# A change to a kernel

A Trainium2 kernel in Tile. Each change is traced through the code before it is run; then its result is given, and at the end why.

## The inputs

From the reference program:

~~~python
D_MODEL = 1024
BATCH = 1
SEQ = 256
DEPTH = 2
N_A = DEPTH // 2
N_B = DEPTH - N_A
CONV_W = 3
N_HEADS = 8
HEAD_DIM = D_MODEL // N_HEADS
BLOCK = 256
TOPK = 3
Q_CHUNK = 32
ROT_DIM = HEAD_DIM // 4
ROPE_THETA = 500000.0
MEM_LEN = 256
MEM_HEADS = 4
MEM_HEAD_DIM = D_MODEL // MEM_HEADS
D_FF = ((8 * D_MODEL + 3 * 256 - 1) // (3 * 256)) * 256
EPS = 1e-6
kernel_name = "yoco_shortconv_moba_hybrid"
_drawn_inputs = setup_inputs
def setup_inputs(seed: int = 0) -> dict:
    key = jax.random.key(seed)
    ks = jax.random.split(key, 24)
    f32 = jnp.float32
    def w(k, shape, fan_in):
        return jax.random.normal(k, shape, f32) * (fan_in ** -0.5)
    def gain(k, shape):
        return 1.0 + 0.02 * jax.random.normal(k, shape, f32)
    x = jax.random.normal(ks[0], (BATCH, SEQ, D_MODEL), f32)
    mem = jax.random.normal(ks[1], (BATCH, MEM_LEN, D_MODEL), f32)
    offset = jax.random.randint(ks[2], (BATCH, 1), 0, 8192, dtype=jnp.int32)
    positions = offset + jnp.arange(SEQ, dtype=jnp.int32)[None, :]
    return {
        "x": x,
        "mem": mem,
        "positions": positions,
        "norm_mix": gain(ks[3], (DEPTH, D_MODEL)),
        "norm_mem": gain(ks[4], (DEPTH, D_MODEL)),
        "norm_memkv": gain(ks[5], (DEPTH, D_MODEL)),
        "norm_ffn": gain(ks[6], (DEPTH, D_MODEL)),
        "norm_final": gain(ks[7], (D_MODEL,)),
        "conv_w_in": w(ks[8], (N_A, D_MODEL, 3 * D_MODEL), D_MODEL),
        "conv_w": w(ks[9], (N_A, CONV_W, D_MODEL), CONV_W),
        "conv_w_out": w(ks[10], (N_A, D_MODEL, D_MODEL), D_MODEL),
        "kv_norm": gain(ks[11], (D_MODEL,)),
        "w_kv": w(ks[12], (D_MODEL, 2 * D_MODEL), D_MODEL),
        "moba_w_q": w(ks[13], (N_B, D_MODEL, D_MODEL), D_MODEL),
        "moba_w_o": w(ks[14], (N_B, D_MODEL, D_MODEL), D_MODEL),
        "mem_w_q": w(ks[15], (DEPTH, D_MODEL, D_MODEL), D_MODEL),
        "mem_w_kv": w(ks[16], (DEPTH, D_MODEL, 2 * D_MODEL), D_MODEL),
        "mem_w_o": w(ks[17], (DEPTH, D_MODEL, D_MODEL), D_MODEL),
        "ffn_w_gu": w(ks[18], (DEPTH, D_MODEL, 2 * D_FF), D_MODEL),
        "ffn_w_down": w(ks[19], (DEPTH, D_FF, D_MODEL), D_FF),
    }
def setup_inputs(seed=0):
    import zlib
    import numpy as np
    out = dict(_drawn_inputs(seed))
    spreads = {}
    factors = {'norm_mem': 8.0, 'norm_memkv': 8.0, 'norm_ffn': 3.506, 'norm_final': 2.867, 'kv_norm': 8.0}
    for name, (base, spread) in spreads.items():
        noise = np.random.default_rng([zlib.crc32(name.encode()), seed]).standard_normal(out[name].shape)
        drawn = base * np.exp(spread * noise) if base else spread * noise
        out[name] = __import__('jax').numpy.asarray(drawn.astype(out[name].dtype))
    for name, factor in factors.items():
        out[name] = (out[name] * factor).astype(out[name].dtype)
    return out
~~~

## The kernel

This version passes the check below. Parts that the changes do not touch are left out, as marked.

~~~python
import math
from contextlib import ExitStack
import numpy as np
import concourse.bass as bass
import concourse.tile as tile
from concourse import mybir
from concourse._compat import with_exitstack
from concourse.masks import make_identity
F32 = mybir.dt.float32
F32R = mybir.dt.float32r
BF16 = mybir.dt.bfloat16
I32 = mybir.dt.int32
AF = mybir.ActivationFunctionType
OP = mybir.AluOpType
AX = mybir.AxisListType
P = 128
D = 1024
KD = D // P
T = 256
NH = 8
MH = 4
ROT = 32
HR = ROT // 2
DFF = 2816
NP = DFF // 256
EPS = 1e-6
MASKED = -1e30
LAG = 3
ROW_PAIRS = 2
RAWS = 5
WBUFS = 10
HALVES = 8
PAIRS = 4
SLACK = 100
COLD = 4700
HOLD = 300
AMPLE = 2
BANKWISE = 5
class Clock:
    COST = {"act": (50, 0.875), "dve": (67, 1.04), "pool": (460, 0.0)}
    def __init__(self):
        self.free = dict(pe=1300.0, act=0.0, dve=0.0, pool=0.0, dma=0.0)
        self.writes = {}
        self.last = 0.0
        self.table = None
    @property
    def now(self):
        return self.free["pe"]
    @staticmethod
    def span(ap):
        if ap.space == bass.MemoryType.PSUM:
            return ap.tensor.name, 0, 0
        return ap.tensor.name, ap.offset, ap.offset + sum(st * (n - 1) for st, n in ap.ap[1:])
    def ready(self, ap):
        name, a, b = self.span(ap)
        return max((t for c, d, t in self.writes.get(name, ()) if c <= b and a <= d), default=0.0)
    def note(self, engine, ns, outs, ins, latency=140):
        if engine == "pe" and self.now < COLD:
            ns *= 2
        start = max([self.free[engine]] + [self.ready(i) for i in ins])
        self.free[engine] = start + ns
        self.last = start + ns + latency
        for o in outs:
            name, a, b = self.span(o)
            kept = [w for w in self.writes.get(name, ()) if not (a <= w[0] and w[1] <= b)]
            self.writes[name] = kept + [(a, b, self.last)]
class Timed:
    def __init__(self, clock, name, engine):
        self.clock, self.name, self.engine = clock, name, engine
    def __getattr__(self, op):
        call = getattr(self.engine, op)
        def issue(out, *args, **kw):
            extra = [kw[k] for k in ("accum_out",) if kw.get(k) is not None]
            ins = [a for a in list(args) + list(kw.values()) if isinstance(a, bass.AP)]
            fixed, each = self.clock.COST[self.name]
            aps = sum(math.prod(a.shape[1:]) == 1 for a in ins)
            wide = max([math.prod(a.shape[1:]) for a in [out] + ins])
            for func in args:
                if func in (AF.Exp, AF.Silu, AF.Sin) and func != self.clock.table:
                    self.clock.table = func
                    fixed += 1280
            self.clock.note(self.name, fixed + each * wide + 80 * aps, [out] + extra,
                            [a for a in ins if not any(a is e for e in extra)])
            return call(out, *args, **kw)
        return issue
class Side:
    def __init__(self, clock, **free):
        self.clock = clock
        self.open = []
        self.free = {kind: [0.0] * n for kind, n in free.items()}
        self.feed = None
    def start(self, gen):
        item = [0.0, gen, False, False, False]
        self.open.append(item)
        self.step(item, self.clock.last)
        return item
    def step(self, item, last=0.0):
# ... lines 98 to 100 left out
        try:
            self.clock.last = last
            pause = next(item[1])
            item[0] = self.clock.last if pause is None else self.clock.now + pause
            item[4] = pause == 0
        except StopIteration:
            item[2] = True
            self.open.remove(item)
        item[3] = False
    def poll(self):
        for item in sorted(self.open, key=lambda i: i[0]):
            if not item[2] and item[0] <= self.clock.now:
                self.step(item)
        soon = any(self.clock.now <= i[0] <= self.clock.now + HOLD for i in self.open)
        self.feed.pump(soon)
    def others(self, item=None):
        for other in list(self.open):
            if other is not item and not other[2]:
                self.step(other)
    def finish(self, item):
        while not item[2]:
            self.step(item)
            if not item[2] and item[4]:
                self.others(item)
    def hold(self, kind):
        free = self.free[kind]
        while not free or min(free) > self.clock.now:
            yield 0 if not free else min(free) - self.clock.now
        free.remove(min(free))
    def grab(self, kind):
        free = self.free[kind]
        while not free:
            self.others()
        free.remove(min(free))
    def give(self, kind):
        self.free[kind].append(self.clock.last)
class Feed:
    def __init__(self, clock, items, load, high, low):
        self.clock, self.items, self.load, self.high, self.low = clock, items, load, high, low
        self.loaded = self.highs = self.lows = self.taken = self.freed = 0
        self.raw, self.ready = {}, {}
        self.hooks = {}
        self.limit = 5
    def load_to(self, n):
        while self.loaded < min(n, self.limit, len(self.items)):
            for hook in self.hooks.pop(self.loaded, ()):
                hook()
            self.raw[self.loaded] = self.load(self.items[self.loaded])
            self.loaded += 1
    def next_high(self):
        n = self.highs
        assert n - self.freed < WBUFS
        self.clock.free["act"] = max(self.clock.free["act"], self.clock.now)
        self.load_to(n + 1)
        self.ready[n] = self.high(self.items[n], self.raw[n])
        self.highs += 1
    def next_low(self):
        n = self.lows
        self.low(self.items[n], self.raw.pop(n), *self.ready[n])
        self.lows += 1
        self.load_to(self.lows + RAWS)
    def pump(self, soon):
        if soon and sum(it["halves"] for it in self.items[self.taken:self.lows]) >= AMPLE:
            return
        now, free = self.clock.now, self.clock.free
        n = self.lows
        if n < self.highs and free["dve"] <= now + SLACK and self.clock.ready(self.ready[n][0]) <= now + SLACK:
            self.next_low()
        n = self.highs
        if n < self.loaded and n - self.freed < WBUFS and free["act"] <= now + SLACK:
            if self.clock.ready(self.raw[n]) <= now + SLACK:
                self.next_high()
    def split_next(self):
        self.next_high()
        self.next_low()
    def take(self, name):
        n = self.taken
        assert self.items[n]["name"] == name, (name, self.items[n]["name"])
        self.taken += 1
        while self.highs <= n:
            self.next_high()
        while self.lows <= n:
            self.next_low()
        return self.ready.pop(n)
    def free(self, n=1):
        self.freed += n
class Act:
    def __init__(self, side, units):
        self.side, self.units, self.jobs = side, units, {}
    def parts(self, k, c=slice(None)):
        return [self.units[k // 4][:, k % 4, r, c] for r in range(2)]
    def need(self, k, halves=(0, 1)):
        for h in halves:
            for key in ((h, k // 4), (h, ("head", k // 2))):
                for job in self.jobs.pop(key, ()):
                    self.side.finish(job)
    def add_job(self, h, g, job):
        self.jobs.setdefault((h, g), []).append(job)
@with_exitstack
def yoco_kernel(
# ... lines 201 to 205 left out
):
    nc = tc.nc
    inv_freq = [float(np.float32(500000.0 ** (-2.0 * i / ROT))) for i in range(HR)]
    const = ctx.enter_context(tc.tile_pool(name="const", bufs=1))
    raws = ctx.enter_context(tc.tile_pool(name="raws", bufs=RAWS))
    wts = ctx.enter_context(tc.tile_pool(name="wts", bufs=WBUFS))
    acts = ctx.enter_context(tc.tile_pool(name="acts", bufs=8))
    halves = ctx.enter_context(tc.tile_pool(name="halves", bufs=HALVES))
    gains = ctx.enter_context(tc.tile_pool(name="gains", bufs=1))
    small = ctx.enter_context(tc.tile_pool(name="small", bufs=4))
    pairs = ctx.enter_context(tc.tile_pool(name="pairs", bufs=PAIRS))
    feat = ctx.enter_context(tc.tile_pool(name="feat", bufs=2))
    ps_acc = ctx.enter_context(tc.tile_pool(name="ps_acc", bufs=4, space=bass.MemoryType.PSUM))
    ps_gu = ctx.enter_context(tc.tile_pool(name="ps_gu", bufs=2, space=bass.MemoryType.PSUM))
    ps_tp = ctx.enter_context(tc.tile_pool(name="ps_tp", bufs=2, space=bass.MemoryType.PSUM))
    ctx.enter_context(tc.manual_schedule())
    clock = Clock()
    vector, scalar, pool = (Timed(clock, n, e) for n, e in
                            (("dve", nc.vector), ("act", nc.scalar), ("pool", nc.gpsimd)))
    side = Side(clock, tp=2, gu=2, half=HALVES, pair=PAIRS)
    def acc_tile(name):
        return ps_acc.tile([P, 512], F32, tag="acc", name=name)
    def gu_tile(name):
        return ps_gu.tile([P, 2, T], F32, tag="gu", name=name)
    def tp_tile(name):
        return ps_tp.tile([P, 4, P], F32, tag="tp", name=name)
    def half_tile(name, shape=(P, 512)):
        side.grab("half")
        return held_half(name, shape)
    def held_half(name, shape=(P, 512)):
        return halves.tile(list(shape), F32, tag="half", name=name)
    def new_act(name):
        return Act(side, [acts.tile([P, 4, 2, T], F32R, tag="unit", name=f"{name}_{g}") for g in range(2)])
    def unit_f32(name, shape):
        return acts.tile(shape, F32, tag="unit", name=name)
    def tok(h):
        return slice(h * P, (h + 1) * P)
    def bank(b):
        return slice(b * 512, (b + 1) * 512)
    def mm(o, l, r, start, stop, ns):
        nc.tensor.matmul(o, l, r, start=start, stop=stop)
        clock.note("pe", ns, [o], [l, r], 200)
    def transpose(o, i):
        nc.tensor.transpose(o, i, ident[:i.shape[0], :i.shape[0]])
        clock.note("pe", 109, [o], [i], 200)
    def mm3(o, a, b, start, stop):
        ns = 0.4167 * math.prod(b[0].shape[1:]) + 2
        mm(o, a[0], b[1], start, False, ns)
        side.poll()
        mm(o, a[1], b[0], False, False, ns)
        side.poll()
        mm(o, a[0], b[0], False, stop, ns)
    def load(dst, src):
        nc.sync.dma_start(dst, src)
        clock.free["dma"] = max(clock.free["dma"], clock.now + 1100)
        clock.note("dma", 1.43 * math.prod(dst.shape[1:]), [dst], [], 900)
    def row_plan(name, w, c0, gain=None, pieces=1, halves=1):
        return [dict(name=f"{name}_{k}", src=w[k * P:(k + 1) * P, c0:c0 + D], a=1, b=D,
                     gain=None if gain is None else (gain, k), pieces=pieces if k < 2 else 1,
                     halves=halves) for k in range(KD)]
    def col_plan(name, w, c0):
        return [dict(name=f"{name}_{g}", src=w[g * 512:(g + 1) * 512, c0:c0 + T], a=4, b=T, gain=None, pieces=1,
                     halves=2) for g in range(2)]
    def load_chunk(it):
        raw = raws.tile([P, it["a"], it["b"]], F32, tag="raw", name=f"raw_{it['name']}")
        src = it["src"].rearrange("(a p) n -> p a n", p=P)
        n = it["b"] // it["pieces"]
        for i in range(it["pieces"]):
            load(raw[:, :, i * n:(i + 1) * n], src[:, :, i * n:(i + 1) * n])
        return raw
    def split(hi, lo, src):
        scalar.copy(hi, src)
        vector.tensor_sub(lo, src, hi)
    def chunk_pieces(it):
        n = it["b"] // it["pieces"]
        return [slice(i * n, (i + 1) * n) for i in range(it["pieces"])]
    def split_high(it, raw):
        hi = wts.tile([P, it["a"], it["b"]], F32R, tag="hi", name=f"hi_{it['name']}")
        lo = wts.tile([P, it["a"], it["b"]], F32R, tag="lo", name=f"lo_{it['name']}")
        for c in chunk_pieces(it):
            if it["gain"] is None:
                scalar.copy(hi[:, :, c], raw[:, :, c])
            else:
                scalar.activation(hi[:, :, c], raw[:, :, c], AF.Copy, scale=gain_col(*it["gain"]))
        return hi, lo
    def split_low(it, raw, hi, lo):
        for c in chunk_pieces(it):
            if it["gain"] is None:
                vector.tensor_sub(lo[:, :, c], raw[:, :, c], hi[:, :, c])
            else:
                vector.scalar_tensor_tensor(lo[:, :, c], raw[:, :, c], gain_col(*it["gain"]), hi[:, :, c],
                                            op0=OP.mult, op1=OP.subtract)
    def ffn_steps():
        steps, n = [], 0
        for jp in range(NP):
            steps.append(("gu", jp))
            while jp >= ROW_PAIRS and n < min(jp - 2, NP - LAG):
                steps.append(("down", n))
                n += 1
        return steps, list(range(n, NP))
    def ffn_plan(l):
        steps, last = ffn_steps()
        plan = []
        for kind, jp in steps + [("down", jp) for jp in last]:
            if kind == "gu":
                plan += col_plan(f"wg{l}_{jp}", ffn_w_gu[l], jp * T)
                plan += col_plan(f"wu{l}_{jp}", ffn_w_gu[l], DFF + jp * T)
            else:
                for k in (2 * jp, 2 * jp + 1):
                    plan.append(dict(name=f"wd{l}_{k}", src=ffn_w_down[l][k * P:(k + 1) * P, :], a=1, b=D,
                                     gain=None, pieces=1, halves=2))
        return plan
    def q_plan(l):
        return [it for jp in range(4) for it in col_plan(f"mq{l}_{jp}", mem_w_q[l], jp * T)]
    plan = row_plan("memk0", mem_w_kv[0], 0, "memkv0", pieces=2, halves=2)
    for jp in range(4):
        for i, name in ((1, "wc"), (2, "wu"), (0, "wb")):
            plan += col_plan(f"{name}_{jp}", conv_w_in[0], i * D + jp * T)
    plan += row_plan("cout", conv_w_out[0], 0) + row_plan("memv0", mem_w_kv[0], D, "memkv0")
    plan += q_plan(0) + row_plan("mo0", mem_w_o[0], 0) + ffn_plan(0)
    plan += row_plan("k1", w_kv, 0, "kv") + row_plan("q1", moba_w_q[0], 0, "mix1") + row_plan("v1", w_kv, D, "kv")
    plan += row_plan("memk1", mem_w_kv[1], 0, "memkv1", halves=2) + row_plan("o1", moba_w_o[0], 0)
    plan += row_plan("memv1", mem_w_kv[1], D, "memkv1")
    plan += q_plan(1) + row_plan("mo1", mem_w_o[1], 0) + ffn_plan(1)
    feed = side.feed = Feed(clock, plan, load_chunk, split_high, split_low)
    def mm_rows(acc, act, k, h, w, b, start, stop):
        act.need(k, (h,))
        mm3(acc, act.parts(k, tok(h)), [r[:, 0, bank(b)] for r in w], start, stop)
        side.poll()
    def mm_cols(acc, act, w, j):
        for k in range(KD):
            act.need(k)
            x_both = act.units[k // 4][:, k % 4].rearrange("p r t -> p (r t)")
            hi, lo = (r[:, k % 4, j * P:(j + 1) * P] for r in w[k // 4])
            mm(acc.rearrange("p r t -> p (r t)"), hi, x_both, k == 0, False, 0.4167 * 2 * T + 2)
            side.poll()
            mm(acc[:, 0, :], lo, act.parts(k)[0], False, k == KD - 1, 0.4167 * T + 2)
            side.poll()
    def col_sum(acc, t):
        scalar.copy(t, acc[:, 1, :])
        yield
        vector.tensor_add(t, t, acc[:, 0, :])
        yield
    STRAIGHT = [(0, k, b) for k in range(KD) for b in range(2)] + \
        [(1, k, b) for k in range(BANKWISE) for b in range(2)] + \
        [(1, k, b) for b in range(2) for k in range(BANKWISE, KD)]
    LATE = [(0, k, b) for k in range(6) for b in range(2)] + [(1, k, b) for k in range(2) for b in range(2)] + \
        [(0, k, b) for k in (6, 7) for b in range(2)] + \
        [(1, k, b) for k in range(2, BANKWISE) for b in range(2)] + \
        [(1, k, b) for b in range(2) for k in range(BANKWISE, KD)]
    def proj_rows(act, name, done, order=STRAIGHT):
        chunks, accs = {}, {}
        for h, k, b in order:
            if (h, b) not in accs:
                accs[h, b] = acc_tile(f"acc_{name}_{h}_{b}")
            if k not in chunks:
                chunks[k] = feed.take(f"{name}_{k}")
            if h == 1 and b == 1:
                feed.free()
            mm_rows(accs[h, b], act, k, h, chunks[k], b, k == 0, k == KD - 1)
            if k == KD - 1:
                done(h, b, accs[h, b])
    def turn_parts(src, dst, h, g, gain=None):
        yield from side.hold("tp")
        pt = tp_tile("pt_h")
        for i in range(4):
            transpose(pt[:, i, :], src[:, i * P:(i + 1) * P])
        yield
        if gain is not None:
            yield from side.hold("half")
            t = held_half("xg", (P, 4, P))
            g0 = gain_col(gain, 4 * g)
            g4 = bass.AP(tensor=g0.tensor, offset=g0.offset, ap=[g0.ap[0], [1, 4], [0, P]])
            vector.tensor_mul(t, pt, g4)
            side.give("tp")
            yield
            pt = t
        yield from split_steps(dst.units[g][:, :, 0, tok(h)], dst.units[g][:, :, 1, tok(h)], pt,
                               "tp" if gain is None else "half")
    def split_steps(hi, lo, pt, kind="tp"):
        scalar.copy(hi, pt)
        yield
        vector.tensor_sub(lo, pt, hi)
        side.give(kind)
        yield
    def square_half(src, ss, b):
        junk = small.tile([P, 512], BF16, tag="junk", name="junk", bufs=2)
        scalar.activation(junk[:, :src.shape[1]], src, AF.Square, accum_out=ss[:, b:b + 1])
    def rstd_from(ss, rs):
        part = small.tile([P, 1], F32, tag="msp", name="msp")
        vector.tensor_scalar(part, ss[:, 0:1], 1.0 / D, EPS, op0=OP.mult, op1=OP.add)
        ms = small.tile([P, 1], F32, tag="ms", name="ms")
        vector.tensor_scalar(ms, ss[:, 1:2], 1.0 / D, part, op0=OP.mult, op1=OP.add)
        pool.tensor_tensor(rs, ms, neg_half, op=OP.pow)
    def load_gain(vec, name):
        g = gains.tile([P, D], F32, tag="gain", name=name)
        load(g, bass.AP(tensor=vec.tensor, offset=vec.offset, ap=[[0, P], [1, D]]))
        return g
    def keep(dst, acc, scale, b):
        if b == 0:
            scalar.activation(dst, acc, AF.Copy, scale=scale)
        else:
            vector.tensor_scalar(dst, acc, scale, None, op0=OP.mult)
    ident = const.tile([P, P], F32, name="ident")
    make_identity(nc, ident)
    neg_half = const.tile([P, 1], F32, name="neg_half")
    nc.gpsimd.memset(neg_half, -0.5)
    ones = const.tile([P, P], F32, name="ones")
    nc.gpsimd.memset(ones, 1.0)
    m_rs = const.tile([P, 2], F32, name="m_rs")
    m_rsb = const.tile([P, T], F32, name="m_rsb")
    g_cols = const.tile([P, 2, 7 * KD], F32, name="g_cols")
    GAINS = {"memkv0": (0, 0), "memkv1": (0, 1), "mem0": (1, 0), "mem1": (1, 1), "kv": (1, 2), "mix1": (1, 3)}
    def gain_col(name, k):
        t, i = GAINS[name]
        return g_cols[:, t, i * KD + k:i * KD + k + 1]
    def load_mem(h):
        ms = []
        for b in range(2):
            m = half_tile(f"m_{h}_{b}")
            load(m, mem[0, tok(h), bank(b)])
            ms.append(m)
        return ms
    def load_rows(n, vecs, name):
        r = half_tile(name)
        at = 0
        for v in vecs:
            v = v.rearrange("a (j p) -> (a j) p", p=P) if len(v.shape) == 2 else v.rearrange("(j p) -> j p", p=P)
            load(r[at:at + v.shape[0], :P], v)
            at += v.shape[0]
        return r[:at, :P]
    m0, m1 = [None, None], [None, None]
    def load_start(b):
        for h, m in enumerate((m0, m1)):
            m[b] = half_tile(f"m_{h}_{b}")
            load(m[b], mem[0, tok(h), bank(b)])
    load_start(0)
    g_rows0 = load_rows(16, [norm_memkv], "g_rows0")
    mT0 = new_act("mT0")
    feed.load_to(2)
    load_start(1)
    feed.load_to(RAWS)
    warm = acc_tile("warm")
    def warm_up(n):
        for _ in range(n):
            transpose(warm[:, :P], ident)
    warm_up(10)
    def cols_from_rows(t, rows):
        pt = tp_tile("pt_g")
        transpose(pt[:, 0, :rows.shape[0]], rows)
        vector.tensor_copy(g_cols[:, t, :rows.shape[0]], pt[:, 0, :rows.shape[0]])
    def start_transpose(i):
        h, g = divmod(i, 2)
        pt = tp_tile("pt_m")
        for j in range(4):
            transpose(pt[:, j, :], (m0, m1)[h][g][:, j * P:(j + 1) * P])
        return pt
    def start_split(i, pt):
        h, g = divmod(i, 2)
        u = mT0.units[g]
        split(u[:, :, 0, tok(h)], u[:, :, 1, tok(h)], pt)
    pt0 = start_transpose(0)
    cols_ps = acc_tile("cols_ps")
    transpose(cols_ps[:, :16], g_rows0)
    side.give("half")
    vector.tensor_copy(g_cols[:, 0, :16], cols_ps[:, :16])
    start_split(0, pt0)
    start_split(2, start_transpose(2))
    feed.split_next()
    warm_up(6)
    def turn_rest():
        for i in (1, 3):
            while clock.ready(m0[1] if i == 1 else m1[1]) > clock.now:
                yield 100
            yield from turn_parts((m0, m1)[i // 2][1], mT0, i // 2, 1)
# ... lines 481 to 483 left out
    def mem_rstd(ms, h):
        ss = small.tile([P, 2], F32, tag="ss", name="ss")
        for b in range(2):
            square_half(ms[b], ss, b)
        yield
        rstd_from(ss, m_rs[:, h:h + 1])
    def start_rstd():
# ... lines 491 to 495 left out
        for _ in range(4):
            side.give("half")
        yield 3000
        yield from side.hold("tp")
        pb = tp_tile("pb_rs")
        for h in range(2):
            diag = small.tile([P, P], F32, tag="diag", name="diag", bufs=1)
            vector.tensor_scalar(diag, ident, m_rs[:, h:h + 1], None, op0=OP.mult)
            yield
            mm(pb[:, h, :], ones, diag, True, True, 218)
            yield
        vector.tensor_copy(m_rsb, pb[:, :2, :].rearrange("p a b -> p (a b)"))
        side.give("tp")
    rstd_job = side.start(start_rstd())
    def mem_keys(name, mT, wait, ready=None):
        kT = Act(side, [])
        accs = [acc_tile(f"acc_{name}_{b}") for b in range(4)]
        def bank_done(b):
            yield wait[b]
            yield from side.hold("half")
            k_sb = held_half("k_sb", (P, 2, T))
            vector.tensor_mul(k_sb, accs[b].rearrange("p (a t) -> p a t", a=2),
                                 m_rsb[:, None, :].to_broadcast([P, 2, T]))
            yield
            u, j0 = kT.units[b // 2], 2 * (b % 2)
            scalar.copy(u[:, j0:j0 + 2, 0, :], k_sb)
            yield
            vector.tensor_sub(u[:, j0:j0 + 2, 1, :], k_sb, u[:, j0:j0 + 2, 0, :])
            side.give("half")
        def step(k, w, j, passes=((0, 0), (0, 1), (1, 0))):
            acc = accs[j // 2][:, (j % 2) * T:(j % 2 + 1) * T]
            mT.need(k)
            x = mT.parts(k)
            for a, b in passes:
                mm(acc, w[a][:, 0, j * P:(j + 1) * P], x[b], k == a == b == 0 and j % 2 == 0,
                   k == KD - 1 and a == 1 and j % 2 == 1, 0.4167 * T + 2)
                side.poll()
        for k in range(KD - 2):
            w = feed.take(f"{name}_{k}")
            if k == 0:
                for j0 in (0, 4):
                    for one in ((0, 0), (0, 1), (1, 0)):
                        for j in range(j0, j0 + 4):
                            step(k, w, j, (one,))
                feed.free()
                continue
            for j in range(KD):
                if j == KD - 1:
                    feed.free()
                step(k, w, j)
        ws = [feed.take(f"{name}_{k}") for k in (KD - 2, KD - 1)]
        for b in range(4):
            for i in range(2):
                for j in (2 * b, 2 * b + 1):
                    step(KD - 2 + i, ws[i], j)
            if ready is not None:
                side.finish(ready)
            if b % 2 == 0:
                kT.units.append(acts.tile([P, 4, 2, T], F32R, tag="unit", name=f"{name}_u{b // 2}"))
            kT.add_job(b % 2, b // 2, side.start(bank_done(b)))
        feed.free(2)
        return kT
    def mem_values(name, mT):
        vs = [acts.tile([P, 2, D], F32R, tag="unit", name=f"{name}_{h}") for h in range(2)]
        def keep_parts(h, b, acc):
            hi, lo = (vs[h][:, r, bank(b)] for r in range(2))
            scalar.activation(hi, acc, AF.Copy, scale=m_rs[:, h:h + 1])
            yield
            vector.scalar_tensor_tensor(lo, acc, m_rs[:, h:h + 1], hi, op0=OP.mult, op1=OP.subtract)
        jobs = []
        proj_rows(mT, name, lambda h, b, acc: jobs.append(side.start(keep_parts(h, b, acc))))
        return vs, jobs
    x_sb = const.tile([P, 2, D], F32, name="x_sb")
    stats, rstd = {}, {}
    def squares(h, b):
        if b == 0:
            stats[h] = small.tile([P, 2], F32, tag="ss", name="ss")
        square_half(x_sb[:, h, bank(b)], stats[h], b)
        if b == 1:
            yield
            rstd[h] = small.tile([P, 1], F32, tag="rs", name="rs")
            rstd_from(stats[h], rstd[h])
            yield
    class Plain:
        def __init__(self, name, gain=None):
            self.act = None
            self.name, self.gain = name, gain
        def fill(self, h, b):
            if self.act is None:
                self.act = new_act(self.name)
            def run():
                yield
                yield from turn_parts(x_sb[:, h, bank(b)], self.act, h, b, self.gain)
                yield from squares(h, b)
            self.act.add_job(h, b, side.start(run()))
    class Normed:
        def __init__(self, name, vec):
            self.act = None
            self.name, self.vec = name, vec
        def load_gain(self):
            self.gain = load_gain(self.vec, f"g_{self.name}")
        def fill(self, h, b):
            if self.act is None:
                self.act = new_act(self.name)
            if b == 0:
                self.first = side.start(self.square_first(h))
            else:
                job = side.start(self.run(h, self.first))
                for g in range(2):
                    self.act.add_job(h, g, job)
        def square_first(self, h):
            yield
            yield from squares(h, 0)
        def run(self, h, first):
            yield
            side.finish(first)
            yield from squares(h, 1)
            hns = []
            for g in range(2):
                yield from side.hold("half")
                hn = held_half("hn")
                vector.scalar_tensor_tensor(hn, x_sb[:, h, bank(g)], rstd[h], self.gain[:, bank(g)],
                                               op0=OP.mult, op1=OP.mult)
                hns.append(hn)
            yield
            for g in range(2):
                yield from turn_parts(hns[g], self.act, h, g)
                side.give("half")
    def residual(into):
        def done(h, b, acc):
            xs = x_sb[:, h, bank(b)]
            vector.tensor_add(xs, xs, acc)
            into.fill(h, b)
        return done
    in_mix = Normed("mix0", norm_mix[0])
    cs = const.tile([P, 2, 2, ROT], F32, name="cs")
    causal = const.tile([P, P], F32, name="causal")
    cw = const.tile([P, 3 * KD], F32, name="cw")
    def tables():
# ... lines 635 to 637 left out
        g_rows1 = load_rows(32, [norm_mem, kv_norm, norm_mix[1]], "g_rows1")
        cw_rows = load_rows(3 * KD, [conv_w[0]], "cw_rows")
        while max(clock.ready(g_rows1), clock.ready(cw_rows)) > clock.now:
            yield 500
        yield from side.hold("tp")
        pt = tp_tile("pt_c")
        transpose(pt[:, 0, :32], g_rows1)
        transpose(pt[:, 1, :3 * KD], cw_rows)
        side.give("half")
        side.give("half")
        yield
        vector.tensor_copy(g_cols[:, 1, :32], pt[:, 0, :32])
        vector.tensor_copy(cw, pt[:, 1, :3 * KD])
        side.give("tp")
        yield
    def angles():
        freq = const.tile([P, HR], F32, name="freq")
        for i in range(HR):
            nc.gpsimd.memset(freq[:, i:i + 1], inv_freq[i])
        pos_i = const.tile([P, 2], I32, name="pos_i")
# ... lines 658 to 660 left out
        pos_f = const.tile([P, 2], F32, name="pos_f")
        vector.tensor_copy(pos_f, pos_i)
        ang = const.tile([P, 2, HR], F32, name="ang")
        for h in range(2):
            vector.tensor_scalar(ang[:, h, :], freq, pos_f[:, h:h + 1], None, op0=OP.mult)
        turns = const.tile([P, 2, HR], F32, name="turns")
        magic = 1.5 * 2.0 ** 23
        vector.tensor_scalar(turns, ang, 1.0 / (2.0 * math.pi), magic, op0=OP.mult, op1=OP.add)
        yield
        vector.tensor_scalar(turns, turns, magic, None, op0=OP.subtract)
        rest = 2.0 * math.pi
        for bits in (5, 16, 24, 60):
            part = math.floor(rest * 2.0 ** bits) / 2.0 ** bits
            rest -= part
            vector.scalar_tensor_tensor(ang, turns, -part, ang, op0=OP.mult, op1=OP.add)
            yield
        lim = 3.1415925
        vector.tensor_scalar(ang, ang, lim, -lim, op0=OP.min, op1=OP.max)
        yield
        cosang = const.tile([P, 2, HR], F32, name="cosang")
        vector.scalar_tensor_tensor(cosang, ang, -1.0, ang, op0=OP.mult, op1=OP.max)
        vector.tensor_scalar(cosang, cosang, -1.0, math.pi / 2, op0=OP.mult, op1=OP.add)
        yield
        for i in range(2):
# ... lines 685 to 687 left out
    def start_x():
        in_mix.load_gain()
        for h in range(2):
            for b in range(2):
                load(x_sb[:, h, bank(b)], x[0, tok(h), bank(b)])
        def norm_x():
            while clock.ready(x_sb[:, 0, bank(0)]) > clock.now:
                yield 200
            for h in range(2):
                for b in range(2):
                    in_mix.fill(h, b)
                    yield 500
        x_job.append(side.start(norm_x()))
    x_job = []
    feed.hooks[5] = [start_x]
    feed.hooks[14] = [lambda: x_job.append(side.start(tables()))]
    feed.limit = len(plan)
    feed.load_to(feed.lows + RAWS)
    memk0 = mem_keys("memk0", mT0, (1, 3000, 6000, 9000), rstd_job)
    def short_conv(act, into):
        yT = new_act("yT")
        def gate_sum(acc, c):
            yield from col_sum(acc, c)
            side.give("gu")
        def conv(j, acc, pieces, jobs):
            z, u = pieces
            yield from col_sum(acc, u)
            side.give("gu")
            side.finish(jobs[0])
            vector.tensor_mul(z, z, u)
            side.finish(x_job[1])
            yield
            y = u
            scalar.activation(y, z, AF.Copy, scale=cw[:, 2 * KD + j:2 * KD + j + 1])
            yield
            for i in (1, 2):
                tap = cw[:, (2 - i) * KD + j:(2 - i) * KD + j + 1]
                vector.scalar_tensor_tensor(y[:, i:], z[:, :T - i], tap, y[:, i:], op0=OP.mult, op1=OP.add)
            yield
        def out_gate(j, acc, pieces, jobs):
            b = feat.tile([P, T], F32, tag="f2", name="b_sb")
            yield from col_sum(acc, b)
            side.finish(jobs[1])
            y = pieces[1]
            vector.tensor_mul(y, y, b)
            yield
            u = yT.units[j // 4]
            scalar.copy(u[:, j % 4, 0, :], y)
            yield
            vector.tensor_sub(u[:, j % 4, 1, :], y, u[:, j % 4, 0, :])
            yield
        for jp in range(4):
            wc, wu, wb = ([feed.take(f"{name}_{jp}_{g}") for g in range(2)] for name in ("wc", "wu", "wb"))
            for jj in range(2):
                j = 2 * jp + jj
                pieces = [feat.tile([P, T], F32, tag=f"f{i}", name=f"conv{i}") for i in range(2)]
                jobs = []
                for i, w in enumerate((wc, wu)):
                    side.grab("gu")
                    cu = gu_tile("cu")
                    mm_cols(cu, act, w, jj)
                    if jj:
                        feed.free(2)
                    jobs.append(side.start(gate_sum(cu, pieces[i]) if i == 0 else conv(j, cu, pieces, jobs)))
                pb = acc_tile("pb").rearrange("p (r t) -> p r t", r=2)
                mm_cols(pb, act, wb, jj)
                if jj:
                    feed.free(2)
                job = side.start(out_gate(j, pb, pieces, jobs))
                for h in range(2):
                    yT.add_job(h, j // 4, job)
        proj_rows(yT, "cout", residual(into))
    def softmax(s, p, scale, minus):
        mx = small.tile([P, 2], F32, tag="mx", name="mx")
        vector.tensor_reduce(mx, s, axis=AX.X, op=OP.max)
        nb = small.tile([P, 2], F32, tag="nb", name="nb")
        if isinstance(minus, float):
            vector.tensor_scalar(nb, mx, minus, None, op0=OP.mult)
        else:
            vector.tensor_mul(nb, mx, minus)
        yield
        sums = small.tile([P, 2], F32, tag="sums", name="sums")
        for i in range(2):
            scalar.activation(p[:, i, :], s[:, i, :], AF.Exp, bias=nb[:, i:i + 1],
                              scale=scale if isinstance(scale, float) else scale[:, i:i + 1],
                              accum_out=sums[:, i:i + 1])
        side.give("gu")
        yield
        ri = small.tile([P, 2], F32, tag="ri", name="ri")
# ... lines 777 to 780 left out
    def mem_attention(l, kT, values, src, into):
        act = src.act
        vs, v_jobs = values
        oT = new_act(f"oT_mem{l}")
        sc = small.tile([P, 2, 2], F32, tag="sc", name="sc", bufs=1)
        def scales():
            for h in range(2):
                for i, f in enumerate((1.0 / 16.0, -1.0 / 16.0)):
                    vector.tensor_scalar(sc[:, i, h:h + 1], rstd[h], f, None, op0=OP.mult)
            yield
        def q_part(acc, q, dt):
            t = feat.tile([P, T], F32, tag=f"f{dt}", name="q_sb")
            yield from col_sum(acc, t)
            scalar.copy(q[:, dt, 0, :], t)
            yield
            vector.tensor_sub(q[:, dt, 1, :], t, q[:, dt, 0, :])
            yield
        def attend(n, q, q_jobs):
# ... lines 799 to 804 left out
            for dt in range(2):
                kT.need(2 * n + dt)
            for h in range(2):
                for dt in range(2):
                    mm3(s[:, h, :], [q[:, dt, r, tok(h)] for r in range(2)], kT.parts(2 * n + dt), dt == 0, dt == 1)
            side.give("pair")
            yield
            yield from side.hold("half")
            p = held_half("p", (P, 2, T))
            yield from softmax(s, p, sc[:, 0, :], sc[:, 1, :])
            yield from side.hold("tp")
            pt = tp_tile("pt_p")
            for mt in range(2):
                for h in range(2):
                    transpose(pt[:, 2 * mt + h, :], p[:, h, mt * P:(mt + 1) * P])
            side.give("half")
            yield from side.hold("pair")
            pT = pairs.tile([P, 2, 2, T], F32R, tag="pair", name="pT")
# ... lines 823 to 828 left out
            for dt in range(2):
                c = slice((2 * n + dt) * P, (2 * n + dt + 1) * P)
                for mt in range(2):
                    mm3(po[:, dt, :], [vs[mt][:, r, c] for r in range(2)], [pT[:, mt, r, :] for r in range(2)],
                        mt == 0, mt == 1)
            side.give("pair")
            yield
            u, j0 = oT.units[n // 2], 2 * (n % 2)
            yield from split_steps(u[:, j0:j0 + 2, 0, :], u[:, j0:j0 + 2, 1, :], po)
        into.load_gain()
        for jp in range(4):
            w = [feed.take(f"mq{l}_{jp}_{g}") for g in range(2)]
            side.grab("pair")
            q = pairs.tile([P, 2, 2, T], F32R, tag="pair", name="q")
            q_jobs = []
            for dt in range(2):
                acc = acc_tile("q_acc").rearrange("p (r t) -> p r t", r=2)
                mm_cols(acc, act, w, dt)
                if jp == dt == 0:
                    side.start(scales())
                q_jobs.append(side.start(q_part(acc, q, dt)))
            feed.free(2)
            job = side.start(attend(jp, q, q_jobs))
            for h in range(2):
                oT.add_job(h, ("head", jp), job)
        proj_rows(oT, f"mo{l}", residual(into), LATE)
    def swiglu(l, src, done, fine_end=False, at_end=None):
        act = src.act
        guT = Act(side, [])
        def unit_of(j):
            if j // 4 == len(guT.units):
                guT.units.append(acts.tile([P, 4, 2, T], F32R, tag="unit", name=f"guT{l}_{j // 4}"))
            return guT.units[j // 4], j % 4
        def gu_w(jp):
            return [[feed.take(f"{name}{l}_{jp}_{g}") for g in range(2)] for name in ("wg", "wu")]
        def silu(src):
            sg = feat.tile([P, T], F32, tag="f0", name="sg")
            scalar.activation(sg, src, AF.Silu)
            return sg
        def times(sg, up):
            gg = feat.tile([P, T], F32, tag="f1", name="gg")
            vector.tensor_mul(gg, up, sg)
            return gg
        def gate_up_rows(jp, w, h):
            side.grab("gu")
            gu = gu_tile("gu")
            for part in range(2):
                for k in range(KD):
                    act.need(k, (h,))
                    mm3(gu[:, part, :], act.parts(k, tok(h)), [r[:, k % 4, :] for r in w[part][k // 4]],
                        k == 0, k == KD - 1)
                    side.poll()
            u, j0 = unit_of(2 * jp)
            def turn():
                sg = silu(gu[:, 0, :])
                yield
                gg = times(sg, gu[:, 1, :])
                side.give("gu")
                yield
                yield from side.hold("tp")
                pt = tp_tile("pt_g")
                for i in range(2):
                    transpose(pt[:, i, :], gg[:, i * P:(i + 1) * P])
                yield
                yield from split_steps(u[:, j0:j0 + 2, 0, tok(h)], u[:, j0:j0 + 2, 1, tok(h)], pt[:, :2, :])
            guT.add_job(h, jp // 2, side.start(turn()))
        def gate_up(jp):
            w = gu_w(jp)
            for jj in range(2):
                u, j = unit_of(2 * jp + jj)
                pieces = [feat.tile([P, T], F32, tag=f"f{i}", name=f"gu_sb{i}") for i in range(2)]
                gate = None
                for part in range(2):
# ... lines 902 to 904 left out
                    if jj:
                        feed.free(2)
                    if part == 0:
                        gate = side.start(gate_steps(gu, pieces[0]))
                    else:
                        job = side.start(up_steps(gu, pieces, gate, u[:, j, 0, :], u[:, j, 1, :]))
                for h in range(2):
                    guT.add_job(h, (2 * jp + jj) // 4, job)
        def gate_steps(gu, g):
            yield from col_sum(gu, g)
            side.give("gu")
            scalar.activation(g, g, AF.Silu)
            yield
        def up_steps(gu, pieces, gate, hi, lo):
            yield from col_sum(gu, pieces[1])
            side.give("gu")
            side.finish(gate)
            g, up = pieces
            vector.tensor_mul(up, up, g)
            yield
            scalar.copy(hi, up)
            yield
            vector.tensor_sub(lo, up, hi)
            yield
        def down_w(jp):
            return [feed.take(f"wd{l}_{2 * jp + i}") for i in range(2)]
        def down(jp, w, h, b, acc=None, c=(0, 512), first=0, end=NP - 1):
            for i in range(2):
                k = 2 * jp + i
                guT.need(k, (h,))
                mm3(accs[h][b][:, c[0]:c[1]] if acc is None else acc, guT.parts(k, tok(h)),
                    [r[:, 0, b * 512 + c[0]:b * 512 + c[1]] for r in w[i]],
                    k == 2 * first, k == 2 * end + 1)
                side.poll()
# ... lines 939 to 944 left out
        accs = [[acc_tile(f"ff{l}_{h}_{b}") for b in range(2)] for h in range(2)]
# ... lines 946 to 979 left out
    def moba(src, into):
# ... lines 981 to 986 left out
        def turned(dst, key):
            def turn(h, b, acc, r):
# ... lines 989 to 991 left out
                t = small.tile([P, 2, 4, ROT], F32, tag="rope", name="rope", bufs=1)
# ... lines 993 to 1008 left out
                side.give("tp")
            def done(h, b, acc):
                turning[key, h, b] = side.start(turn(h, b, acc, half_tile("r")))
            return done
# ... lines 1013 to 1057 left out
        def mem_bank(g):
            mT1.units.append(acts.tile([P, 4, 2, T], F32R, tag="unit", name=f"mT1_{g}"))
            def turn_mem(h):
                yield 2000 * h
                yield from turn_parts(m_rows[h][g], mT1, h, g)
                side.give("half")
            for h in range(2):
                mT1.add_job(h, g, side.start(turn_mem(h)))
        mem_bank(0)
        oT = new_act("oT_moba")
        def attend_all():
            yield 1500
            for h in range(2):
                for hp in range(4):
                    attending[h, hp] = side.start(attend(h, hp, oT))
                    yield 4000
        every = side.start(attend_all())
        v_jobs = {}
        def keep_v(h, b, acc):
            keep(v_sb[:, h, bank(b)], acc, rstd[h], b)
            v_jobs[h, b] = True
# ... lines 1079 to 1087 left out
    def finish(h, b, acc, c=(0, 512)):
# ... lines 1089 to 1093 left out
        junk = small.tile([P, 512], BF16, tag="junk", name="junk", bufs=2)
        sq = small.tile([P, 1], F32, tag="sq", name="sq")
        scalar.activation(junk[:, :xs.shape[1]], xs, AF.Square, accum_out=sq)
        ms = small.tile([P, 1], F32, tag="ms", name="ms")
# ... lines 1098 to 1102 left out
        if end:
            rs = small.tile([P, 1], F32, tag="rs", name="rs")
# ... lines 1105 to 1123 left out
_INS = ["x", "mem", "positions", "norm_mix", "norm_mem", "norm_memkv", "norm_ffn", "norm_final",
        "conv_w_in", "conv_w", "conv_w_out", "kv_norm", "w_kv", "moba_w_q", "moba_w_o",
        "mem_w_q", "mem_w_kv", "mem_w_o", "ffn_w_gu", "ffn_w_down"]
def kernel(**inputs):
# ... lines 1128 to 1131 left out
    for name in _INS:
        a = np.ascontiguousarray(inputs[name])
        arrays[f"in_{name}_dram"] = a
        args.append(nc.dram_tensor(f"in_{name}_dram", a.shape, mybir.dt.from_np(a.dtype), kind="ExternalInput").ap())
    args.append(nc.dram_tensor("out_dram", (1, T, D), F32, kind="ExternalOutput").ap())
# ... lines 1137 to 1141 left out
~~~

## The check

Each version is built for the chip and then run in the instruction-level simulator with its race detector on. The run must end, and the outputs must be finite and agree with the reference within bounds. A version can fail by a data race, a semaphore race, a deadlock, NaN or inf, wrong values, a read of memory that it has not written, or a refusal by the build. The simulator fills memory that was never written with NaN and refuses most reads of bytes that still belong to an earlier tile. Tile gives a tile its slot at its first write; tiles of one tag take their slots in the order in which the code first writes them, while other ready work may be reordered; a deadlock over slots is found when the kernel is built.

## Change 1, to the kernel above

~~~diff
--- before.py
+++ after.py
@@ -332,6 +332,17 @@
         act.need(k, (h,))
         mm3(acc, act.parts(k, tok(h)), [r[:, 0, bank(b)] for r in w], start, stop)
         side.poll()
+    def mm_rows_pair(accs, act, k, h, w, start, stop):
+        act.need(k, (h,))
+        a = act.parts(k, tok(h))
+        ns = 0.4167 * 512 / 2 + 2
+        for n, (i, j) in enumerate(((0, 1), (1, 0), (0, 0))):
+            for turn in range(2):
+                for half in range(2):
+                    r = slice(64 * half, 64 * half + 64)
+                    b = (half + turn) % 2
+                    mm(accs[b], a[i][r], w[j][r, 0, bank(b)], start and n == turn == 0, stop and n == 2 and turn == 1, ns)
+            side.poll()
     def mm_cols(acc, act, w, j):
         for k in range(KD):
             act.need(k)
@@ -355,6 +366,18 @@
         [(1, k, b) for b in range(2) for k in range(BANKWISE, KD)]
     def proj_rows(act, name, done, order=STRAIGHT):
         chunks, accs = {}, {}
+        if order is STRAIGHT:
+            for h in range(2):
+                accs = [acc_tile(f"acc_{name}_{h}_{b}") for b in range(2)]
+                for k in range(KD):
+                    if h == 0:
+                        chunks[k] = feed.take(f"{name}_{k}")
+                    else:
+                        feed.free()
+                    mm_rows_pair(accs, act, k, h, chunks[k], k == 0, k == KD - 1)
+                for b in range(2):
+                    done(h, b, accs[b])
+            return
         for h, k, b in order:
             if (h, b) not in accs:
                 accs[h, b] = acc_tile(f"acc_{name}_{h}_{b}")
~~~

### Trace

1. The diff, hunk by hunk.
- Hunk 1 adds `mm_rows_pair`: per chunk k it issues 3 × 2 × 2 = 12 matmuls, each contracting over 64 partitions (`r` = 0:64 or 64:128), alternating between two PSUM tiles `accs[0]`, `accs[1]`. It touches the start and stop flags, the F32R operands and the clock time `ns`.
- Hunk 2 adds a branch to `proj_rows` for `order is STRAIGHT`: two tiles of tag "acc" per h, `feed.take` at h = 0, `feed.free()` at h = 1, and both `done` calls after k = 7. LATE calls keep the old loop.

2. Which call reaches the branch first? `mem_keys` does not use `proj_rows`. `short_conv` ends with `proj_rows(yT, "cout", residual(into))` with the default order, and "cout" is the first row plan after the conv columns, ahead of "memv0". So the "cout" projection is the first user. The calls inside moba are left out.

3. Shapes and operands. `a = act.parts(k, tok(h))` gives two views [128, 128]; `a[i][r]` is [64, 128]. `w[j][r, 0, bank(b)]` is [64, 512]. The output `accs[b]` is `ps_acc.tile([P, 512], F32)`: 2048 bytes per partition, one whole bank, all 128 partitions, four quadrants. Both SBUF operands start at partition 0 for half 0 and at 64 for half 1. The Trainium skill, "TensorE: Matmul & The Clock Gate", says the row tile position follows where `lhsT` and `rhs` start, at 0, 32, 64 or 96. Both start together, so half 0 is the row tile at 0 and half 1 the row tile at 64. Whether float32r restricts a 64-row tile, the Trainium skill does not say.

4. Writers before the first read. `act.need(k, (h,))` finishes the jobs that write `yT.units`, as in `mm_rows`. `feed.take` runs `next_high` and `next_low` until chunk n has both `hi` and `lo`. All 128 partitions of each are written by `split_high` and `split_low`, so both halves read written bytes.

5. The loop by hand, h = 0, k = 0, listed as (n, turn, half) → bank, rows, start:
- M1 (0,0,0) → accs[0], rows 0:64, start True
- M2 (0,0,1) → accs[1], rows 64:128, start True
- M3 (0,1,0) → accs[1], rows 0:64, start False
- M4 (0,1,1) → accs[0], rows 64:128, start False
- M5 (1,0,0) → accs[0], rows 0:64
- M6 (1,0,1) → accs[1], rows 64:128
- M7 (1,1,0) → accs[1], rows 0:64
- M8 (1,1,1) → accs[0], rows 64:128
- M9 to M12 repeat the pattern for (i, j) = (0, 0).
A middle trip, k = 4, has the same sequence with no flags. At k = 7, stop is set at n = 2, turn = 1: M11 into accs[1] and M12 into accs[0].

6. Do the flags give the right sums? Each bank gets exactly one start, on its first write: M1 for accs[0], M2 for accs[1]. They are separate live tiles in separate banks, so M2's start does not clear the written-bits of M1. M1 writes all 512 columns on all four quadrants, so M4 accumulates. Each bank gets its one stop on its last write. Per (i, j) pair each bank receives both halves: accs[0] from turn 0 half 0 and turn 1 half 1, accs[1] from turn 0 half 1 and turn 1 half 0. The three pairs are those of `mm3`. Executed one after another, the sums match the old ones up to rounding order.

7. Are two writes into one bank from different row tiles ordered? M2 writes accs[1] from the row tile at 64; the very next TensorE instruction, M3, writes accs[1] from the row tile at 0. No `side.poll()` stands between them: it comes only after the `turn` loop. Both cover the same bank, the same four quadrants and the same 512 columns. The TensorE description cited in step 3 has matmuls starting and ending in program order, but matmuls in different row groups run concurrently, starting about 4 ns apart, while each streams 512 columns. Program order of completion therefore does not separate M2 from M3. The Trainium skill, "PSUM — Partial Sum Buffer", says different row tiles may not access one bank at once, that software must synchronise them, and that such writes into one bank and quadrant raise the collision error at 4 or more fp32 columns. Here there are 512.

8. Does anything close it? Tile serialises same-bank accesses of two different engines within a tile; two TensorE instructions get queue order only, which does not suffice across row tiles of one tiling mode that write one bank and quadrant. The new code has no wait, drain or manual edge between M2 and M3; `mm` only calls `nc.tensor.matmul` and `clock.note`. The alternation `b = (half + turn) % 2` keeps the two matmuls of one turn apart, but puts the last of turn 0 and the first of turn 1 in the same bank. M4 (rows 64:128) and M5 (rows 0:64) meet likewise in accs[0], across the poll. The M2/M3 meeting occurs at every n: 3 per k, 24 per h, 48 per call. This is an unordered PSUM bank conflict, fixed in the instruction stream on every schedule.

9. Slots of tag "acc", bufs = 4. h = 0 takes two, h = 1 takes two more: four live, as the old loop's `accs[h, b]`. On entry to "cout" the last `pb` tiles are read by `out_gate` jobs; M2 now needs the second slot one matmul group earlier. `act.need(0, (0,))` finishes the jobs of j = 0 to 3, and in rotation the two slots taken belong to pb of j = 4 and 5, whose first readers are emitted by `side.start` and `col_sum`. By k = 4 `need` finishes j = 4 to 7. The second `col_sum` step of j = 5 has had the polls of j = 6 and 7 to be emitted. No slot cycle shows in the printed lines.

10. Feed counts. 8 takes at h = 0 and 8 frees at h = 1, as before. `feed.free()` precedes the matmuls of chunk k, so `next_high` may be emitted from a poll inside them into a slot of "hi"; with `n - self.freed < WBUFS` the slot may be chunk k's. The poll after n = 0 precedes later reads at n = 1, 2; ScalarE's write then waits for release by those matmuls. The old `mm_rows` also polled inside `mm3`, and the remaining matmuls of chunk k need nothing from ScalarE beyond units already finished by `need` and chunk k's `hi`, already emitted by `feed.take`. Side transposes emitted in a later poll could wait behind it, a possible deadlock that depends on Clock times and cannot be fixed by hand. `step` is partly left out.

11. Weighing. Shapes, flags and sums are sound. The deadlock of step 10 is only possible. The row-tile collision of M2 and M3 in `accs[1]` is certain and is met at k = 0 of "cout". The version is expected to fail by a PSUM bank conflict.

Verdict before the run: it fails with a data race (chance of passing: 14 in 100).

### Result

The version failed with a data race.

~~~text
PsumBankConflict: PSUM bank conflict (core 0): PE WRITE(acc_cout_0_1_1317) and the earlier PE WRITE(acc_cout_0_1_1317) both use PSUM bank 1, partitions 0-31, and nothing orders them: the earlier instruction is PE instruction #631 and engine PE is only synchronized with PE instructions through #565. PSUM collision: two Tensor Engine matmuls from different row tiles (stationary operands at SBUF partitions 64 and 0, tiling mode 64x128) write the same PSUM bank quadrant (partitions 0-127 and 0-127) without ordering. The PE array runs different row tiles of one tiling mode concurrently; on trn2 this is NRT error 1004 (PSUM_COLLISION) at 4 or more fp32 columns per matmul and silently wrong sums at 1-2 columns.
Prior Instruction I-1319 :  PE Matmult out=[dt.float32@acc_cout_0_1_1317_set:[[512, 128], [1, 512]]] in=[dt.float32r@lo_cout_0_1117_set+66048:[[1024, 64], [1, 512]], dt.float32r@yT_0_578_set+131072:[[2048, 64], [1, 128]]] start_tensor_calc=True stop_tensor_calc=False tile_size=(64, 128) tile_position=(64, 0) 
Current Instruction I-1320 :  PE Matmult out=[dt.float32@acc_cout_0_1_1317_set:[[512, 128], [1, 512]]] in=[dt.float32r@lo_cout_0_1117_set+512:[[1024, 64], [1, 512]], dt.float32r@yT_0_578_set:[[2048, 64], [1, 128]]] start_tensor_calc=False stop_tensor_calc=False tile_size=(64, 128) tile_position=(0, 0) 
~~~

## Trying a fix

Steps 7 and 8 found this: I-1319 is M2, rows 64:128, and I-1320 is M3, rows 0:64, both into `acc_cout_0_1_1317`, bank 1, with PE synchronized only through #565. The repair gives each row tile its own bank and adds the two sums afterwards.

~~~diff
--- before.py
+++ after.py
@@ -333,14 +333,12 @@
         mm3(acc, act.parts(k, tok(h)), [r[:, 0, bank(b)] for r in w], start, stop)
         side.poll()
-    def mm_rows_pair(accs, act, k, h, w, start, stop):
+    def mm_rows_pair(accs, act, k, h, w, b, start, stop):
         act.need(k, (h,))
         a = act.parts(k, tok(h))
         ns = 0.4167 * 512 / 2 + 2
         for n, (i, j) in enumerate(((0, 1), (1, 0), (0, 0))):
-            for turn in range(2):
-                for half in range(2):
-                    r = slice(64 * half, 64 * half + 64)
-                    b = (half + turn) % 2
-                    mm(accs[b], a[i][r], w[j][r, 0, bank(b)], start and n == turn == 0, stop and n == 2 and turn == 1, ns)
+            for half in range(2):
+                r = slice(64 * half, 64 * half + 64)
+                mm(accs[half], a[i][r], w[j][r, 0, bank(b)], start and n == 0, stop and n == 2, ns)
             side.poll()
     def mm_cols(acc, act, w, j):
@@ -365,17 +363,27 @@
         [(1, k, b) for k in range(2, BANKWISE) for b in range(2)] + \
         [(1, k, b) for b in range(2) for k in range(BANKWISE, KD)]
+    acc_jobs = []
+    def add_halves(accs):
+        for c in (slice(0, T), slice(T, 2 * T)):
+            t = small.tile([P, T], F32, tag="junk", name="junk", bufs=2)
+            scalar.copy(t, accs[1][:, c])
+            vector.tensor_add(accs[0][:, c], accs[0][:, c], t)
+        return accs[0]
     def proj_rows(act, name, done, order=STRAIGHT):
         chunks, accs = {}, {}
         if order is STRAIGHT:
             for h in range(2):
-                accs = [acc_tile(f"acc_{name}_{h}_{b}") for b in range(2)]
-                for k in range(KD):
-                    if h == 0:
-                        chunks[k] = feed.take(f"{name}_{k}")
-                    else:
-                        feed.free()
-                    mm_rows_pair(accs, act, k, h, chunks[k], k == 0, k == KD - 1)
                 for b in range(2):
-                    done(h, b, accs[b])
+                    if h == 0 and b == 1:
+                        while acc_jobs:
+                            side.finish(acc_jobs.pop())
+                    accs = [acc_tile(f"acc_{name}_{h}_{b}_{half}") for half in range(2)]
+                    for k in range(KD):
+                        if h == b == 0:
+                            chunks[k] = feed.take(f"{name}_{k}")
+                        elif h == b == 1:
+                            feed.free()
+                        mm_rows_pair(accs, act, k, h, chunks[k], b, k == 0, k == KD - 1)
+                    done(h, b, add_halves(accs))
             return
         for h, k, b in order:
@@ -576,5 +584,7 @@
             if b % 2 == 0:
                 kT.units.append(acts.tile([P, 4, 2, T], F32R, tag="unit", name=f"{name}_u{b // 2}"))
-            kT.add_job(b % 2, b // 2, side.start(bank_done(b)))
+            job = side.start(bank_done(b))
+            acc_jobs.append(job)
+            kT.add_job(b % 2, b // 2, job)
         feed.free(2)
         return kT
~~~

Each bank now has one row tile as its only writer while its tile lives; reuse goes through the ScalarE and VectorE readers. The sum borrows a 1024-byte slot of tag "junk", so SBUF does not grow. Two "acc" tiles serve each (h, b), four slots exist. The new risk is a slot cycle, since slots come round after two groups; finishing the `mem_keys` jobs before the second group removes the longest delay. Left-out moba jobs may still hold one. Chance of passing: 70 in 100.

The patched version passed the check.

The run confirms that one "acc" tile per row tile cures the fault; the patched version was not run on a chip. "one row tile as its only writer" holds for TensorE alone: `add_halves` also writes `accs[0]` on VectorE. The `acc_jobs` hunk, whose "removes the longest delay" is a guess, was not tested alone and is not proven. The patch gives up `done` straight from matmul sums: each (h, b) first needs two ScalarE copies and two VectorE adds, one of each per 256 columns.

## Why change 1 failed

The rule stands in the message and in the Trainium skill, "PSUM — Partial Sum Buffer": different row tiles of one tiling mode run concurrently and must not write one bank and quadrant unless software orders them. At this width a chip raises the collision error, so it is harmed too (not run). The original `mm_rows` contracts over all 128 partitions, one row tile, where queue order suffices.

The trace in hindsight. Step 7 decided it, with the flags and row positions that the message shows. The result settles step 3's doubt in part: the build accepted float32r with a 64x128 tile. It also settles steps 9 and 10 for change 1: the build produced a program, so there was no slot deadlock. Step 9 rested on Clock-dependent emission and on partly left-out `step`; step 10's deadlock was a guess, and the patched version still calls `feed.free()` before a chunk's last matmuls, at h = b = 1.

To carry over. When a change splits the contraction into row tiles, list the output tile and operand start partition of each consecutive matmul. Two row tiles of one tiling mode must not write one PSUM bank and quadrant on queue order alone; each needs its own PSUM tile, or a wait or an explicit drain between the writes.
